# A change to a kernel

A Trainium2 kernel in Tile for eight cores. Each change is traced through the code before it is run; then its result is given, and at the end why.

## The inputs

From the reference program:

~~~python
D_MODEL = 2048
BATCH = 1
SEQ = 512
DEPTH = 2
CHUNK = 64
N_MEM = 256
N_A_LAYERS = DEPTH // 2
N_B_LAYERS = DEPTH - N_A_LAYERS
D_RNN = 3 * D_MODEL // 4
RNN_BLOCK = 128
N_RNN_BLOCKS = D_RNN // RNN_BLOCK
CONV_WIDTH = 4
LRU_C = 8.0
SB_HEAD_DIM = 128
D_SB = 3 * D_MODEL // 4
N_SB_HEADS = D_SB // SB_HEAD_DIM
N_MEM_HEADS = 4
MEM_HEAD_DIM = 128
D_MEM = N_MEM_HEADS * MEM_HEAD_DIM
D_MIX = D_RNN + D_MEM
Q_BLOCK = 128
EPS = 1e-6
kernel_name = "yoco_rglru_stickbreaking_memory_trunk"
_drawn_inputs = setup_float32
def setup_float32(seed: int = 0) -> dict:
    key = jax.random.key(0)
    ks = jax.random.split(key, 24)
    f32 = jnp.float32
    def normal(k, shape, scale):
        return jax.random.normal(k, shape, f32) * scale
    def gain(k, shape):
        return 1.0 + 0.02 * jax.random.normal(k, shape, f32)
    a_pow = jax.random.uniform(ks[13], (N_A_LAYERS, D_RNN), f32, 0.9, 0.999)
    s = a_pow ** (1.0 / LRU_C)
    lru_lambda = jnp.log(s) - jnp.log1p(-s)
    return {
        "x": normal(ks[0], (BATCH, SEQ, D_MODEL), 1.0),
        "mem": normal(ks[1], (BATCH, N_MEM, D_MODEL), 1.0),
        "mem_norm": gain(ks[2], (D_MODEL,)),
        "w_mem_kv": normal(ks[3], (DEPTH, D_MODEL, 2 * D_MEM), D_MODEL ** -0.5),
        "norm_a": gain(ks[4], (N_A_LAYERS, D_MODEL)),
        "w_in_a": normal(ks[5], (N_A_LAYERS, D_MODEL, 2 * D_RNN + 2 * D_MEM), D_MODEL ** -0.5),
        "conv_w": normal(ks[6], (N_A_LAYERS, CONV_WIDTH, D_RNN), CONV_WIDTH ** -0.5),
        "conv_b": normal(ks[7], (N_A_LAYERS, D_RNN), 0.01),
        "w_rec_gate": normal(ks[8], (N_A_LAYERS, N_RNN_BLOCKS, RNN_BLOCK, RNN_BLOCK), RNN_BLOCK ** -0.5),
        "b_rec_gate": normal(ks[9], (N_A_LAYERS, D_RNN), 0.01),
        "w_in_gate": normal(ks[10], (N_A_LAYERS, N_RNN_BLOCKS, RNN_BLOCK, RNN_BLOCK), RNN_BLOCK ** -0.5),
        "b_in_gate": normal(ks[11], (N_A_LAYERS, D_RNN), 0.01),
        "lru_lambda": lru_lambda,
        "w_out_a": normal(ks[12], (N_A_LAYERS, D_MIX, D_MODEL), D_MIX ** -0.5),
        "kv_norm": gain(ks[14], (D_MODEL,)),
        "w_kv": normal(ks[15], (D_MODEL, 2 * D_SB), D_MODEL ** -0.5),
        "norm_b": gain(ks[16], (N_B_LAYERS, D_MODEL)),
        "w_in_b": normal(ks[17], (N_B_LAYERS, D_MODEL, 2 * D_SB + 2 * D_MEM), D_MODEL ** -0.5),
        "w_out_b": normal(ks[18], (N_B_LAYERS, D_SB + D_MEM, D_MODEL), (D_SB + D_MEM) ** -0.5),
        "final_norm": gain(ks[19], (D_MODEL,)),
    }
def setup_float32(seed=0):
    import zlib
    import numpy as np
    out = dict(_drawn_inputs(seed))
    spreads = {}
    factors = {'mem_norm': 8.0,
     'norm_a': 6.601,
     'b_rec_gate': 8.0,
     'b_in_gate': 8.0,
     'kv_norm': 8.0,
     'norm_b': 8.0,
     'final_norm': 2.916}
    for name, (base, spread) in spreads.items():
        noise = np.random.default_rng([zlib.crc32(name.encode()), seed]).standard_normal(out[name].shape)
        drawn = base * np.exp(spread * noise) if base else spread * noise
        out[name] = __import__('jax').numpy.asarray(drawn.astype(out[name].dtype))
    for name, factor in factors.items():
        out[name] = (out[name] * factor).astype(out[name].dtype)
    return out
def setup_inputs():
    return {k: jnp.asarray(v).astype(jnp.bfloat16) for k, v in setup_float32(0).items()}
~~~

## The kernel

This version passes the check below.

~~~python
import ml_dtypes
import numpy as np
import concourse.bass as bass
import concourse.tile as tile
from concourse import mybir
BF = mybir.dt.bfloat16
F32 = mybir.dt.float32
H = mybir.dt.float16
ALU = mybir.AluOpType
AF = mybir.ActivationFunctionType
AX = mybir.AxisListType
D = 2048
EPS = 1e-6
SCALE = 128 ** -0.5
ALL8 = ("core_a", "core_b", "hbm")
CH = [(0, 256), (256, 256)]
GRP = [[0, 1], [2], [3]]
def input_shard_spec():
    return {
        "w_mem_kv": ("core_a", None, ("core_b", "hbm")),
        "w_out_a": (None, None, ALL8),
        "w_out_b": (None, None, ALL8),
        "final_norm": (ALL8,),
    }
def kernel(tc, ins, outs):
    nc = tc.nc
    with (
        tc.sbuf_pool(name="per", bufs=1) as per,
        tc.sbuf_pool(name="wk", bufs=2) as wk,
        tc.psum_pool(name="ps", bufs=2) as ps,
    ):
        E = mybir.EngineType
        with tc.manual_schedule(engines={E.PE, E.Activation, E.DVE, E.Pool, E.SP}):
            body(tc, nc, ins, outs[0], per, wk, ps)
def run(g):
    for _ in g:
        pass
def weave(main, bg):
    main, bg = iter(main), iter(bg)
    budget = 0
    done = False
    for w in main:
        budget -= w
        while budget <= 0 and not done:
            n = next(bg, None)
            if n is None:
                done = True
            else:
                budget += n
    if not done:
        run(bg)
def chain(*gs):
    for g in gs:
        yield from g
def body(tc, nc, ins, out, per, wk, ps):
    V, S, G, PE = nc.vector, nc.scalar, nc.gpsimd, nc.tensor
    def P(shape, dt, name):
        return per.tile(shape, dt, name=name)
    def acc(name):
        return ps.tile([128, 2, 256], F32, name=name, tag="acc", bufs=2)
    def misc(shape, dt, name):
        return ps.tile(shape, dt, name=name, tag="misc", bufs=2)
    def obank(name):
        return ps.tile([128, 2, 128], F32, name=name, tag="oo", bufs=2)
    def tp(shape, name, dt=H):
        return ps.tile(shape, dt, name=name, tag="tp", bufs=2)
    pid = nc.sync.partition_id()
    hi = pid // 6
    off_x = nc.sync.snap(pid * 256 + hi * 1536)
    off_g = nc.sync.snap(pid * 256 + hi * 512 + 1536)
    off_k = nc.sync.snap(pid % 6 * 256)
    off_v = nc.sync.snap(off_k + 1536)
    off_b = nc.sync.snap(pid % 6 * 2)
    off_d = nc.sync.snap(pid * 256)
    off_s = nc.sync.snap(pid * 128)
    par = PE.snap(PE.partition_id() % 2)
    eye = np.eye(128, dtype=np.float32)
    later = np.where(np.arange(128)[None, :] >= np.arange(128)[:, None], -1e20, 0.0)
    cbt = nc.inline_tensor(np.concatenate([eye, later], axis=1).astype(ml_dtypes.bfloat16), "cbt")
    sel = np.zeros((8, 128, 4), np.float32)
    for r in range(8):
        rec = 1.0 if r < 6 else 0.0
        sel[r, :, 0] = -rec / 16.0
        sel[r, :, 1] = (1.0 - rec) * 0.5
        sel[r, :, 2] = rec * -0.5
    selt = nc.inline_tensor(sel.reshape(1024, 4), "selt")
    consts = P([128, 256], BF, "consts")
    S.dma_start(out=consts[:], in_=cbt[:, :])
    ident, nmask = consts[:, 0:128], consts[:, 128:256]
    selc = P([128, 4], F32, "selc")
    def nat(name):
        return wk.tile([128, D], BF, name=name, tag="nat", bufs=4)
    def W(name):
        return P([128, 16, 256], BF, name)
    def kview(ap):
        return ap.rearrange("(k p) n -> p k n", p=128)
    last = []
    def load(dst, src):
        i = nc.sync.dma_start(out=dst, in_=src)
        if len(last) >= 4:
            tc.add_manual_dep(i.ins, last[-4].ins.name,
                              mybir.DependencyInfo(mybir.DependencyClass.Sync, mybir.DependencyReason.DATA),
                              reason="keep the DMA queues short")
        last.append(i)
    def load_w(w, view, step=4):
        for k in range(0, 16, step):
            load(w[:, k:k + step, :], view[:, k:k + step, :])
    def load_t(t, view):
        for j in range(2):
            load(t[:, 1024 * j:1024 * j + 1024], view[:, 1024 * j:1024 * j + 1024])
    xf, mf = ins["x"][0], ins["mem"][0]
    wmk = wk.tile([128, 16, 256], BF, name="wmk", tag="wmk", bufs=1)
    wax, wag, woa = W("wax"), W("wag"), W("woa")
    raw = {n: W(n) for n in ("wkk", "wkv", "wbq", "wbg")}
    wkk, wkv, wbq, wbg = (raw[n][:].bitcast(H) for n in ("wkk", "wkv", "wbq", "wbg"))
    xo = P([128, 4, 256], BF, "xo")
    wri = P([128, 2, 2, 128], BF, "wri")
    fg = P([128, 256], BF, "fg")
    pt = P([128, 128], BF, "pt")
    ptb = P([16, 128], BF, "ptb")
    V.memset(pt[:], 0.0)
    for i, n in enumerate(["norm_a", "mem_norm", "kv_norm", "norm_b"]):
        v = ins[n][0] if len(ins[n].shape) == 2 else ins[n][:]
        S.dma_start(out=pt[16 * i:16 * i + 16, :], in_=v.rearrange("(k p) -> k p", p=128))
    mt = [nat(f"mt{i}") for i in range(2)]
    xt = [nat(f"xt{i}") for i in range(2)]
    wmv = kview(ins["w_mem_kv"][0])
    wia = kview(ins["w_in_a"][0])
    load(mt[0][:, 0:1024], mf[0:128, 0:1024])
    load(mt[1][:, 0:1024], mf[128:256, 0:1024])
    load(mt[0][:, 1024:2048], mf[0:128, 1024:2048])
    load(mt[1][:, 1024:2048], mf[128:256, 1024:2048])
    load_w(wmk, wmv)
    for i in range(2):
        load_t(xt[i], xf[128 * i:128 * i + 128, :])
    row = 0
    for w in range(4):
        nc.sync.dma_start(out=ptb[row:row + 2, :],
                          in_=ins["conv_w"][0, w, bass.ds(off_k, 256)].rearrange("(u p) -> u p", u=2))
        row += 2
    for n in ["conv_b", "b_rec_gate", "b_in_gate", "lru_lambda"]:
        nc.sync.dma_start(out=ptb[row:row + 2, :],
                          in_=ins[n][0, bass.ds(off_k, 256)].rearrange("(u p) -> u p", u=2))
        row += 2
    load_w(wax, wia[:, :, bass.ds(off_x, 256)])
    nc.sync.dma_start(out=selc[:], in_=selt[bass.ds(off_s, 128), :])
    nc.sync.dma_start(out=wri[:, 0], in_=ins["w_rec_gate"][0, bass.ds(off_b, 2)].rearrange("u p n -> p u n"))
    nc.sync.dma_start(out=wri[:, 1], in_=ins["w_in_gate"][0, bass.ds(off_b, 2)].rearrange("u p n -> p u n"))
    load_w(wag, wia[:, :, bass.ds(off_g, 256)])
    for i in range(2, 4):
        xt.append(nat(f"xt{i}"))
        load_t(xt[i], xf[128 * i:128 * i + 128, :])
    kvv = kview(ins["w_kv"][:, :])
    wib = kview(ins["w_in_b"][0])
    load_w(raw["wkk"], kvv[:, :, bass.ds(off_k, 256)])
    load_w(woa, kview(ins["w_out_a"][0]))
    load(xo[:], xf[:, bass.ds(off_d, 256)].rearrange("(a p) n -> p a n", p=128))
    load_w(raw["wbq"], wib[:, :, bass.ds(off_x, 256)])
    load_w(raw["wkv"], kvv[:, :, bass.ds(off_v, 256)])
    load_w(raw["wbg"], wib[:, :, bass.ds(off_g, 256)])
    load(fg[:], ins["final_norm"][:].partition_broadcast(128))
    identh = P([128, 128], H, "identh")
    ident32 = P([128, 128], F32, "ident32")
    ones32 = P([128, 128], F32, "ones32")
    ones1 = P([128, 1], BF, "ones1")
    mhalf = P([128, 2], F32, "mhalf")
    V.memset(ones32[:], 1.0)
    V.memset(ones1[:], 1.0)
    V.memset(mhalf[:], -0.5)
    V.tensor_copy(out=ident32[:], in_=ident)
    V.tensor_copy(out=identh[:], in_=ident)
    GA, GM, GK, GB, CW, CB, BR, LAM = 0, 16, 32, 48, 64, 72, 74, 78
    prm_ps = tp([128, 64], "prm_ps", BF)
    PE.transpose(prm_ps[:], pt[0:64, :], ident[0:64, 0:64])
    prm = P([128, 128], F32, "prm")
    V.tensor_copy(out=prm[:, 0:64], in_=prm_ps[:])
    hb = P([128, 4], F32, "hb")
    lam = prm[:, LAM:LAM + 2]
    la1, la2, sp = P([128, 2], F32, "la1"), P([128, 2], F32, "la2"), P([128, 2], F32, "sp")
    c1, c2 = P([128, 2], F32, "c1"), P([128, 2], F32, "c2")
    cdg = P([128, 8, 128], BF, "cdg")
    def lru_params():
        t = tp([128, 16], "prm_ps2", BF)
        PE.transpose(t[:], ptb[:], ident[0:16, 0:16])
        V.tensor_copy(out=prm[:, 64:80], in_=t[:])
        S.activation(la1[:], lam, AF.Abs)
        S.activation(la2[:], la1[:], AF.Exp, scale=-1.0)
        S.activation(la1[:], la2[:], AF.Ln, bias=1.0)
        V.tensor_scalar(hb[:], prm[:, BR:BR + 4], 0.5, None, op0=ALU.mult)
        V.tensor_scalar(sp[:], lam, -1.0, 0.0, op0=ALU.mult, op1=ALU.max)
        for i in range(8):
            V.tensor_scalar(cdg[:, i, :], ident, prm[:, CW + i:CW + i + 1], None, op0=ALU.mult)
        V.tensor_add(sp[:], sp[:], la1[:])
        V.tensor_scalar(c1[:], sp[:], -8.0, None, op0=ALU.mult)
        V.tensor_scalar(c2[:], sp[:], -4.0, None, op0=ALU.mult)
    kvall = P([128, 8, 512], H, "kvall")
    yall = [P([128, 8, 2 * n], H, f"yall{c}") for c, (_, n) in enumerate(CH)]
    hall = [P([128, 8, 2 * n + 2 * (n // 128)], H, f"hall{c}") for c, (_, n) in enumerate(CH)]
    shared = [kvall] + yall + hall
    def half(t, g):
        f = t[:].rearrange("p r n -> p (r n)")
        w = t.shape[1] * t.shape[2] // 2
        return f[:, w * g:w * g + w].rearrange("p (r n) -> p r n", r=8)
    ydst = [yall[0][:], half(yall[1], 0), half(yall[1], 1)]
    fdst = [hall[0][:], half(hall[1], 0), half(hall[1], 1)]
    def split(dst, src):
        d = dst.rearrange("p (t s) -> p t s", s=2)
        V.tensor_scalar(d[:, :, 0], src, 1.0 / D, None, op0=ALU.mult)
        V.scalar_tensor_tensor(d[:, :, 1], src, 1.0 / D, d[:, :, 0], op0=ALU.mult, op1=ALU.subtract)
    def rstd_of(ssq, n, name, scale=1.0):
        ms = wk.tile([128, 2], F32, name=f"ms_{name}", tag="ms")
        rs = P([128, 2], F32, f"rs_{name}")
        V.tensor_scalar(ms[:, 0:n], ssq, scale, EPS, op0=ALU.mult, op1=ALU.add)
        G.tensor_tensor(rs[:, 0:n], ms[:, 0:n], mhalf[:, 0:n], op=ALU.pow)
        return rs
    def rows(rs, nt, name):
        dg = wk.tile([128, 2, 128], F32, name=f"dg{name}", tag="sq")
        rp = misc([128, 256], F32, f"rp{name}")
        for t in range(nt):
            V.tensor_scalar(dg[:, t, :], ident32[:], rs[:, t:t + 1], None, op0=ALU.mult)
            PE.matmul(rp[:, 128 * t:128 * t + 128], lhsT=ones32[:], rhs=dg[:, t, :], start=True, stop=True)
        R = wk.tile([128, 256], F32, name=f"R{name}", tag="R")
        S.activation(R[:, 0:128 * nt], rp[:, 0:128 * nt], AF.Copy)
        return R
    def sumsq(tiles, name):
        ssq = wk.tile([128, 2], F32, name=f"ssq_{name}", tag="ssq")
        d0 = wk.tile([128, D], BF, name=f"dump0_{name}", tag="tr")
        S.activation(d0[:], tiles[0][:], AF.Square, accum_out=ssq[:, 0:1])
        d1 = wk.tile([128, D], BF, name=f"dump1_{name}", tag="tr")
        V.scalar_tensor_tensor(d1[:], tiles[1][:], 1.0, tiles[1][:], op0=ALU.mult, op1=ALU.mult,
                               accum_out=ssq[:, 1:2])
        return rstd_of(ssq[:], 2, name, 1.0 / D)
    def transposes(tiles, gain, dst, name):
        for k0 in range(0, 16, 4):
            t = tp([128, 4, 256], f"tp_{name}{k0}", BF)
            for k in range(4):
                for i in range(2):
                    PE.transpose(t[:, k, 128 * i:128 * i + 128],
                                 tiles[i][:, 128 * (k0 + k):128 * (k0 + k) + 128], ident)
                yield 1
            for k in range(4):
                gcol = prm[:, gain + k0 + k:gain + k0 + k + 1]
                if k0 % 8:
                    S.activation(dst[:, k0 + k, :], t[:, k, :], AF.Copy, scale=gcol)
                else:
                    V.tensor_scalar(dst[:, k0 + k, :], t[:, k, :], gcol, None, op0=ALU.mult)
    def proj(a, w, src, n):
        for u in range(2):
            for k in range(16):
                PE.matmul(a[:, u, 0:n], lhsT=w[:, k, 128 * u:128 * u + 128], rhs=src(k),
                          start=(k == 0), stop=(k == 15))
                yield 1
    def mem_attend(qs, layer, name, res):
        sc = []
        for u in range(2):
            s = misc([128, 2, 256], F32, f"ms_{name}{u}")
            for t in range(2):
                PE.matmul(s[:, t, :], lhsT=qs[u][:, 128 * t:128 * t + 128],
                          rhs=kvall[:, bass.ds(par + 4 * layer, 1), 256 * u:256 * u + 256].rearrange("p a n -> p (a n)"),
                          start=True, stop=True)
            sc.append(s)
        yield 4
        ps_ = []
        for u in range(2):
            mx = wk.tile([128, 2], F32, name=f"mx_{name}{u}", tag="mx")
            V.tensor_reduce(mx[:], sc[u][:], axis=AX.X, op=ALU.max)
            V.tensor_scalar(mx[:], mx[:], -SCALE, None, op0=ALU.mult)
            p = wk.tile([128, 2, 256], H, name=f"p_{name}{u}", tag="p")
            l = wk.tile([128, 2], F32, name=f"l_{name}{u}", tag="l")
            for t in range(2):
                S.activation(p[:, t, :], sc[u][:, t, :], AF.Exp, bias=mx[:, t:t + 1], scale=SCALE,
                             accum_out=l[:, t:t + 1])
            ps_.append((p, l))
        yield 12
        for u in range(2):
            p, l = ps_[u]
            V.reciprocal(l[:], l[:])
            for t in range(2):
                V.tensor_scalar(p[:, t, :], p[:, t, :], l[:, t:t + 1], None, op0=ALU.mult)
        yield 6
        for u in range(2):
            p, l = ps_[u]
            pT = tp([128, 2, 256], f"pT_{name}{u}")
            for t in range(2):
                for m in range(2):
                    PE.transpose(pT[:, m, 128 * t:128 * t + 128], p[:, t, 128 * m:128 * m + 128], identh)
            pTs = wk.tile([128, 2, 256], H, name=f"pTs_{name}{u}", tag="pTs")
            V.tensor_copy(out=pTs[:], in_=pT[:])
            res.append(pTs)
        yield 8
    with tc.collective(
        replica_groups=[list(range(8))], shared_outs=[t[:] for t in shared], sems=5 + 2 * len(GRP)
    ) as cc:
        free = list(cc.sems)
        def gather(dst, src):
            s = free.pop(0)
            inc = cc.remote_dma_broadcast_einops(dst, src, remote_sem=s, repeat="R p f -> S p R f")
            return lambda: cc.wait_inc(s, inc, acquire=[dst])
        mT = wk.tile([128, 16, 256], H, name="mT", tag="uT")
        run(transposes(mt, GM, mT, "m"))
        rm = rows(sumsq(mt, "m"), 2, "m")
        am = acc("am")
        run(proj(am, wmk, lambda k: mT[:, k, :], 256))
        kvo = P([128, 512], H, "kvo")
        for u in range(2):
            V.tensor_mul(kvo[:, 256 * u:256 * u + 256], am[:, u, :], rm[:])
        wob = wk.tile([128, 16, 256], BF, name="wob", tag="wmk", bufs=1)
        load_w(wob, kview(ins["w_out_b"][0]))
        got_kv = gather(kvall[:], kvo[:])
        vms = P([128, 2, 2, 2, 128], H, "vms")
        def mem_values(layer):
            t = tp([128, 2, 2, 128], f"vt{layer}")
            for u in range(2):
                for m in range(2):
                    PE.transpose(t[:, u, m, :],
                                 kvall[:, bass.ds(par + 4 * layer + 2, 1), 256 * u + 128 * m:256 * u + 128 * m + 128]
                                 .rearrange("p a n -> p (a n)"), identh)
            V.tensor_scalar(vms[:, layer], t[:], selc[:, 1:2], None, op0=ALU.mult)
        xh = P([128, 2, 3 + 512], H, "xh")
        V.memset(xh[:, :, 0:3], 0.0)
        hprev = [None, None]
        ctx = [dict() for _ in CH]
        def a_in(c):
            t0, n = CH[c]
            d = ctx[c]
            uT = wk.tile([128, 16, 256], H, name=f"uT{c}", tag="uT")
            yield from transposes(xt[2 * c:2 * c + 2], GA, uT, f"x{c}")
            R = d["R"] = rows(sumsq(xt[2 * c:2 * c + 2], f"x{c}"), 2, f"x{c}")
            ax = acc(f"ax{c}")
            yield from proj(ax, wax, lambda k: uT[:, k, :], n)
            for u in range(2):
                V.tensor_mul(xh[:, u, 3 + t0:3 + t0 + n], ax[:, u, :], R[:])
            ag = acc(f"ag{c}")
            yield from proj(ag, wag, lambda k: uT[:, k, :], n)
            gr = wk.tile([128, 2, 256], F32, name=f"gra{c}", tag="gr")
            for u in range(2):
                V.tensor_mul(gr[:, u, :], ag[:, u, :], R[:])
            d["gr"] = gr
        def a_chain(c):
            t0, n = CH[c]
            d = ctx[c]
            xc = wk.tile([128, 2, 256], H, name=f"xc{c}", tag="xc")
            for u in range(2):
                cv = misc([128, 256], F32, f"cv{c}{u}")
                for w in range(4):
                    PE.matmul(cv[:], lhsT=cdg[:, 2 * w + u, :], rhs=xh[:, u, t0 + w:t0 + w + n],
                              start=(w == 0), stop=(w == 3))
                V.tensor_scalar(xc[:, u, :], cv[:], prm[:, CB + u:CB + u + 1], None, op0=ALU.add)
            yield 8
            tr = wk.tile([128, 2, 2, 256], F32, name=f"tr{c}", tag="tr")
            for u in range(2):
                gt = misc([128, 2, 256], F32, f"gt{c}{u}")
                for q in range(2):
                    PE.matmul(gt[:, q, :], lhsT=wri[:, q, u, :], rhs=xc[:, u, :], start=True, stop=True)
                for q in range(2):
                    S.activation(tr[:, q, u, :], gt[:, q, :], AF.Tanh, bias=hb[:, 2 * q + u:2 * q + u + 1], scale=0.5)
            yield 8
            aa = wk.tile([128, 2, 256], F32, name=f"aa{c}", tag="aa")
            a2 = wk.tile([128, 2, 256], F32, name=f"a2{c}", tag="a2")
            th = wk.tile([128, 2, 256], F32, name=f"th{c}", tag="th")
            for u in range(2):
                S.activation(aa[:, u, :], tr[:, 0, u, :], AF.Exp, bias=c2[:, u:u + 1], scale=c2[:, u:u + 1])
                S.activation(th[:, u, :], tr[:, 0, u, :], AF.Tanh, bias=c2[:, u:u + 1], scale=c2[:, u:u + 1])
            ix = tr[:, 1]
            V.scalar_tensor_tensor(ix, tr[:, 1], 1.0, xc[:], op0=ALU.add, op1=ALU.mult)
            V.tensor_mul(a2[:], aa[:], aa[:])
            V.scalar_tensor_tensor(a2[:], a2[:], 1.0, th[:], op0=ALU.add, op1=ALU.mult)
            yield 6
            if c == 0:
                got_kv()
                mem_values(0)
            pTs = []
            yield from mem_attend([xh[:, u, 3 + t0:3 + t0 + n] for u in range(2)], 0, f"a{c}", pTs)
            gr = d["gr"]
            tg = wk.tile([128, 2, 256], F32, name=f"tg{c}", tag="tg")
            S.activation(tg[:], gr[:], AF.Tanh, scale=0.5)
            V.scalar_tensor_tensor(tg[:], tg[:], 1.0, gr[:], op0=ALU.add, op1=ALU.mult)
            S.activation(a2[:], a2[:], AF.Sqrt, scale=selc[:, 0:1])
            V.tensor_mul(ix, ix, a2[:])
            hh = P([128, 2, 256], F32, f"hh{c}")
            for u in range(2):
                init = 0.0 if c == 0 else hprev[u]
                V.tensor_tensor_scan(hh[:, u, :], aa[:, u, :], tr[:, 1, u, :], init, op0=ALU.mult, op1=ALU.add)
                hprev[u] = hh[:, u, n - 1:n]
            yield 4
            yy = wk.tile([128, 2, 256], H, name=f"yy{c}", tag="yy")
            for u in range(2):
                om = misc([128, 256], F32, f"om{c}{u}")
                for m in range(2):
                    PE.matmul(om[:], lhsT=vms[:, 0, u, m, :], rhs=pTs[u][:, m, :], start=(m == 0), stop=(m == 1))
                V.tensor_add(th[:, u, :], om[:], hh[:, u, :])
            V.tensor_mul(yy[:], th[:], tg[:])
            d["got_y"] = gather(yall[c][:], yy[:].rearrange("p u n -> p (u n)"))
        hms = []
        def out_a(c):
            t0, n = CH[c]
            nt = n // 128
            ctx[c]["got_y"]()
            ah = acc(f"ah{c}")
            for j in range(2):
                for t in range(nt):
                    PE.matmul(ah[:, j, 128 * t:128 * t + 128], lhsT=xo[:, t0 // 128 + t, 128 * j:128 * j + 128],
                              rhs=ident, start=(t == 0), stop=False)
                for k in range(16):
                    r, u = k // 2, k % 2
                    PE.matmul(ah[:, j, :], lhsT=woa[:, k, 128 * j:128 * j + 128],
                              rhs=yall[c][:, r, n * u:n * u + n], start=False, stop=(k == 15))
                    yield 1
            hm = P([128, 2 * n + 2 * nt], H, f"hm{c}")
            sq = wk.tile([128, 2, 256], BF, name=f"sq{c}", tag="sq")
            S.activation(sq[:], ah[:], AF.Square)
            V.tensor_copy(out=hm[:, 0:2 * n], in_=ah[:].rearrange("p u n -> p (u n)"))
            pss = misc([128, 2], F32, f"pss{c}")
            for t in range(nt):
                for j in range(2):
                    PE.matmul(pss[:, t:t + 1], lhsT=sq[:, j, 128 * t:128 * t + 128], rhs=ones1[:],
                              start=(j == 0), stop=(j == 1))
            split(hm[:, 2 * n:], pss[:, 0:nt])
            ctx[c]["got_h"] = gather(hall[c][:], hm[:])
            hms.append(hm)
        kT = P([128, 2, 512], H, "kT")
        vv = [P([128, 256], H, f"vv{j}") for j in range(4)]
        def fold(n, w, col, eng, ks=range(16)):
            for k in ks:
                eng.tensor_scalar(w[:, k, :], raw[n][:, k, :], prm[:, col + k:col + k + 1], None, op0=ALU.mult)
        def hk(c):
            n = CH[c][1]
            return lambda k: hall[c][:, k // 2, n * (k % 2):n * (k % 2) + n]
        def b_rows(c):
            n = CH[c][1]
            d = ctx[c]
            ss = wk.tile([128, 2], F32, name=f"ss{c}", tag="ss")
            V.tensor_reduce(ss[:], hall[c][:, :, 2 * n:].rearrange("p r (t s) -> p t r s", s=2), axis=AX.XY, op=ALU.add)
            rs = rstd_of(ss[:], 2, f"b{c}")
            d["R"] = rows(rs, 2, f"b{c}")
            vsc = wk.tile([128, 2], F32, name=f"vsc{c}", tag="vsc")
            V.tensor_scalar(vsc[:], rs[:], selc[:, 2:3], None, op0=ALU.mult)
            d["vsc"] = vsc
        def b_qk(c, first=None):
            t0, n = CH[c]
            d = ctx[c]
            ak = acc(f"ak{c}")
            yield from proj(ak, wkk, hk(c), n)
            if first:
                first()
            for u in range(2):
                V.tensor_mul(kT[:, u, t0:t0 + n], ak[:, u, :], d["R"][:])
            qT = d["qT"] = wk.tile([128, 2, 256], H, name=f"qT{c}", tag="qT")
            aq = acc(f"aq{c}")
            yield from proj(aq, wbq, hk(c), n)
            for u in range(2):
                V.tensor_mul(qT[:, u, :], aq[:, u, :], d["R"][:])
        def b_vg(c):
            t0, n = CH[c]
            d = ctx[c]
            av = acc(f"av{c}")
            for t in range(n // 128):
                for k in range(16):
                    PE.matmul(av[:, t, :], lhsT=hk(c)(k)[:, 128 * t:128 * t + 128], rhs=wkv[:, k, :],
                              start=(k == 0), stop=(k == 15))
                    yield 1
                S.activation(vv[t0 // 128 + t][:], av[:, t, :], AF.Copy, scale=d["vsc"][:, t:t + 1])
            ag = acc(f"bg{c}")
            yield from proj(ag, wbg, hk(c), n)
            gr = wk.tile([128, 2, 256], F32, name=f"gr{c}", tag="gr")
            for u in range(2):
                V.tensor_mul(gr[:, u, :], ag[:, u, :], d["R"][:])
            tg = wk.tile([128, 2, 256], F32, name=f"tgb{c}", tag="tg")
            S.activation(tg[:], gr[:], AF.Tanh, scale=0.5)
            V.scalar_tensor_tensor(gr[:], tg[:], 1.0, gr[:], op0=ALU.add, op1=ALU.mult)
            d["gr"] = gr
        def stick_z(c, t, u):
            d = ctx[c]
            i = CH[c][0] // 128 + t
            nk = 128 * (i + 1)
            z = misc([128, 512], F32, f"z{c}{u}{t}")
            PE.matmul(z[:, 0:nk], lhsT=d["qT"][:, u, 128 * t:128 * t + 128], rhs=kT[:, u, 0:nk], start=True, stop=False)
            PE.matmul(z[:, nk - 128:nk], lhsT=ident, rhs=nmask, start=False, stop=True)
            kp = wk.tile([128, 512], F32, name=f"kp{c}{u}{t}", tag="a2")
            S.activation(kp[:, 0:nk], z[:, 0:nk], AF.Sigmoid, scale=-SCALE)
            return kp
        def stick_w(c, t, u, kp):
            i = CH[c][0] // 128 + t
            nk = 128 * (i + 1)
            sc = wk.tile([128, 513], F32, name=f"sc{c}{u}{t}", tag="th")
            V.memset(sc[:, nk:nk + 1], 1.0)
            V.tensor_tensor_scan(sc[:, nk - 1::-1], kp[:, nk - 1::-1], kp[:, nk - 1::-1], 1.0,
                                 op0=ALU.mult, op1=ALU.min)
            wq = wk.tile([128, 512], H, name=f"wq{c}{u}{t}", tag="sq")
            V.scalar_tensor_tensor(wq[:, 0:nk], kp[:, 0:nk], 1.0, sc[:, 1:nk + 1], op0=ALU.subtract, op1=ALU.mult)
            return wq
        def stick_t(c, t, u, wq):
            i = CH[c][0] // 128 + t
            wt = tp([128, 4, 128], f"wt{c}{u}{t}")
            for j in range(i + 1):
                PE.transpose(wt[:, j, :], wq[:, 128 * j:128 * j + 128], identh)
            ws = wk.tile([128, 4, 128], H, name=f"ws{c}{u}{t}", tag="xc")
            S.activation(ws[:, 0:i + 1, :], wt[:, 0:i + 1, :], AF.Copy)
            return ws
        def stick_pv(c, t, u, ws, pTs):
            d = ctx[c]
            i = CH[c][0] // 128 + t
            if u == 0:
                d[f"oo{t}"] = obank(f"oo{c}{t}")
            oo = d[f"oo{t}"]
            for m in range(2):
                PE.matmul(oo[:, u, :], lhsT=vms[:, 1, u, m, :], rhs=pTs[u][:, m, 128 * t:128 * t + 128],
                          start=(m == 0), stop=False)
            for j in range(i + 1):
                PE.matmul(oo[:, u, :], lhsT=vv[j][:, 128 * u:128 * u + 128], rhs=ws[:, j, :],
                          start=False, stop=(j == i))
        sent = []
        def send_y(c, t, yy, off, last_t):
            d = ctx[c]
            if c == 1:
                yy, off = wk.tile([128, 2, 128], H, name=f"yb{t + 2}", tag="yyt"), 0
            V.tensor_mul(yy[:, :, off:off + 128], d[f"oo{t}"][:], d["gr"][:, :, 128 * t:128 * t + 128])
            if last_t:
                g = len(sent)
                sent.append(gather(ydst[g], yy[:].rearrange("p u n -> p (u n)")))
        def b_chain(c, wait_v):
            pTs = []
            d = ctx[c]
            items = [(t, u) for t in range(2) for u in range(2)]
            yield from mem_attend([d["qT"][:, u, :] for u in range(2)], 1, f"b{c}", pTs)
            kp = {0: stick_z(c, *items[0])}
            yield 4
            yy = wk.tile([128, 2, 256], H, name="yb0", tag="yy") if c == 0 else None
            for i, (t, u) in enumerate(items):
                if i + 1 < 4:
                    kp[i + 1] = stick_z(c, *items[i + 1])
                wq = stick_w(c, t, u, kp[i])
                yield 8 + 2 * c
                if i == 3:
                    send_y(c, 0, yy, 0, c == 1)
                ws = stick_t(c, t, u, wq)
                yield 4
                stick_pv(c, t, u, ws, pTs)
            send_y(c, 1, yy, 128, True)
        def out_b(g):
            sent[g]()
            ts = GRP[g]
            nt = len(ts)
            n = 128 * nt
            src = ydst[g]
            ab = acc(f"ab{g}")
            fm = P([128, 258 * nt], H, f"fm{g}")
            sf = wk.tile([128, 2], F32, name=f"sfl{g}", tag="l")
            for a, t in enumerate(ts):
                c = t // 2
                off = 128 * (t % 2)
                for j in range(2):
                    PE.matmul(ab[:, a, 128 * j:128 * j + 128], lhsT=hms[c][:, 256 * j + off:256 * j + off + 128],
                              rhs=ident, start=(j == 0), stop=False)
                for k in range(16):
                    r, u = k // 2, k % 2
                    PE.matmul(ab[:, a, :], lhsT=src[:, r, n * u + 128 * a:n * u + 128 * a + 128], rhs=wob[:, k, :],
                              start=False, stop=(k == 15))
                    yield 1
                sq = wk.tile([128, 256], BF, name=f"sqf{g}{t}", tag="sqf")
                S.activation(sq[:], ab[:, a, :], AF.Square, accum_out=sf[:, a:a + 1])
                V.tensor_mul(fm[:, 256 * a:256 * a + 256], ab[:, a, :], fg[:])
            split(fm[:, 256 * nt:], sf[:, 0:nt])
            ctx[0][f"got_f{g}"] = gather(fdst[g], fm[:])
        def final(g):
            ctx[0][f"got_f{g}"]()
            ts = GRP[g]
            nt = len(ts)
            hc = fdst[g]
            ss = wk.tile([128, 2], F32, name=f"sf{g}", tag="ss")
            V.tensor_reduce(ss[:, 0:nt], hc[:, :, 256 * nt:].rearrange("p r (t s) -> p t r s", s=2), axis=AX.XY, op=ALU.add)
            rs = rstd_of(ss[:, 0:nt], nt, f"f{g}")
            for a, t in enumerate(ts):
                ot = wk.tile([128, 8, 256], BF, name=f"ot{t}", tag="nat", bufs=4)
                for e in range(2):
                    o, i = ot[:, 4 * e:4 * e + 4, :], hc[:, 4 * e:4 * e + 4, 256 * a:256 * a + 256]
                    if e:
                        S.activation(o, i, AF.Copy, scale=rs[:, a:a + 1])
                    else:
                        V.tensor_scalar(o, i, rs[:, a:a + 1], None, op0=ALU.mult)
                    nc.sync.dma_start(out=out[0, 128 * t:128 * t + 128, 1024 * e:1024 * e + 1024],
                                      in_=o.rearrange("p r n -> p (r n)"))
        run(a_in(0))
        lru_params()
        weave(a_in(1), a_chain(0))
        def folds(n, w, col, engs):
            for k in range(16):
                fold(n, w, col, engs[k % len(engs)], [k])
        def a1_then():
            yield from a_chain(1)
        def folding(n, w, col, eng):
            for k in range(16):
                fold(n, w, col, eng, [k])
                yield 1
        folds("wkk", wkk, GK, [V])
        weave(out_a(0), a_chain(1))
        folds("wbq", wbq, GB, [G])
        mem_values(1)
        ctx[0]["got_h"]()
        def first0():
            b_rows(0)
        run(b_qk(0, first0))
        folds("wkv", wkv, GK, [V])
        run(out_a(1))
        folds("wbg", wbg, GB, [V, G])
        def wait_h1():
            ctx[1]["got_h"]()
            yield 0
        weave(chain(b_vg(0), wait_h1(), b_qk(1, lambda: b_rows(1))), b_chain(0, None))
        weave(chain(b_vg(1), out_b(0)), b_chain(1, None))
        final(0)
        for g in range(1, 3):
            run(out_b(g))
        for g in range(1, 3):
            final(g)
~~~

## The check

Each version is built for the chip and then run in the instruction-level simulator with its race detector on. The run must end, and the outputs must be finite and agree with the reference within bounds. A version can fail by a data race, a semaphore race, a deadlock, NaN or inf, wrong values, a read of memory that it has not written, or a refusal by the build. The simulator fills memory that was never written with NaN and refuses most reads of bytes that still belong to an earlier tile. Tile gives a tile its slot at its first write; tiles of one tag take their slots in the order in which the code first writes them, while other ready work may be reordered; a deadlock over slots is found when the kernel is built.

## Change 1, to the kernel above

~~~diff
--- before.py
+++ after.py
@@ -35,23 +35,43 @@
 def run(g):
     for _ in g:
         pass
-def weave(main, bg):
-    main, bg = iter(main), iter(bg)
-    budget = 0
-    done = False
-    for w in main:
-        budget -= w
-        while budget <= 0 and not done:
-            n = next(bg, None)
-            if n is None:
-                done = True
-            else:
-                budget += n
-    if not done:
-        run(bg)
-def chain(*gs):
-    for g in gs:
-        yield from g
+class Weaver:
+    def __init__(self):
+        self.bgs = []
+    def spawn(self, g):
+        self.bgs.append([g, 0])
+    def step(self, b):
+        if callable(b[1]):
+            assert b[1]()
+            b[1] = 0
+        n = next(b[0], None)
+        if n is None:
+            self.bgs.remove(b)
+            return False
+        b[1] = n if callable(n) else b[1] + n
+        return True
+    def tick(self, w):
+        for b in list(self.bgs):
+            if callable(b[1]):
+                if not b[1]():
+                    continue
+                b[1] = 0
+            b[1] -= w
+            while not callable(b[1]) and b[1] <= 0 and self.step(b):
+                pass
+    def join(self, g):
+        for b in list(self.bgs):
+            if b[0] is g:
+                while self.step(b):
+                    pass
+    def main(self, g):
+        for w in g:
+            self.tick(w)
+def hook(g, n, fn):
+    for i, w in enumerate(g):
+        yield w
+        if i + 1 == n:
+            fn()
 def body(tc, nc, ins, out, per, wk, ps):
     V, S, G, PE = nc.vector, nc.scalar, nc.gpsimd, nc.tensor
     def P(shape, dt, name):
@@ -73,6 +93,7 @@
     off_b = nc.sync.snap(pid % 6 * 2)
     off_d = nc.sync.snap(pid * 256)
     off_s = nc.sync.snap(pid * 128)
+    off_ks = S.snap(S.partition_id() % 6 * 256)
     par = PE.snap(PE.partition_id() % 2)
     eye = np.eye(128, dtype=np.float32)
     later = np.where(np.arange(128)[None, :] >= np.arange(128)[:, None], -1e20, 0.0)
@@ -122,6 +143,13 @@
     for i, n in enumerate(["norm_a", "mem_norm", "kv_norm", "norm_b"]):
         v = ins[n][0] if len(ins[n].shape) == 2 else ins[n][:]
         S.dma_start(out=pt[16 * i:16 * i + 16, :], in_=v.rearrange("(k p) -> k p", p=128))
+    for u in range(2):
+        S.dma_start(out=ptb[4 * u:4 * u + 4, :], in_=ins["conv_w"][0, :, bass.ds(off_ks + 128 * u, 128)])
+    row = 8
+    for n in ["conv_b", "b_rec_gate", "b_in_gate", "lru_lambda"]:
+        S.dma_start(out=ptb[row:row + 2, :],
+                    in_=ins[n][0, bass.ds(off_ks, 256)].rearrange("(u p) -> u p", u=2))
+        row += 2
     mt = [nat(f"mt{i}") for i in range(2)]
     xt = [nat(f"xt{i}") for i in range(2)]
     wmv = kview(ins["w_mem_kv"][0])
@@ -133,15 +161,6 @@
     load_w(wmk, wmv)
     for i in range(2):
         load_t(xt[i], xf[128 * i:128 * i + 128, :])
-    row = 0
-    for w in range(4):
-        nc.sync.dma_start(out=ptb[row:row + 2, :],
-                          in_=ins["conv_w"][0, w, bass.ds(off_k, 256)].rearrange("(u p) -> u p", u=2))
-        row += 2
-    for n in ["conv_b", "b_rec_gate", "b_in_gate", "lru_lambda"]:
-        nc.sync.dma_start(out=ptb[row:row + 2, :],
-                          in_=ins[n][0, bass.ds(off_k, 256)].rearrange("(u p) -> u p", u=2))
-        row += 2
     load_w(wax, wia[:, :, bass.ds(off_x, 256)])
     nc.sync.dma_start(out=selc[:], in_=selt[bass.ds(off_s, 128), :])
     nc.sync.dma_start(out=wri[:, 0], in_=ins["w_rec_gate"][0, bass.ds(off_b, 2)].rearrange("u p n -> p u n"))
@@ -224,15 +243,17 @@
         return R
     def sumsq(tiles, name):
         ssq = wk.tile([128, 2], F32, name=f"ssq_{name}", tag="ssq")
-        d0 = wk.tile([128, D], BF, name=f"dump0_{name}", tag="tr")
-        S.activation(d0[:], tiles[0][:], AF.Square, accum_out=ssq[:, 0:1])
-        d1 = wk.tile([128, D], BF, name=f"dump1_{name}", tag="tr")
-        V.scalar_tensor_tensor(d1[:], tiles[1][:], 1.0, tiles[1][:], op0=ALU.mult, op1=ALU.mult,
-                               accum_out=ssq[:, 1:2])
+        for i in range(2):
+            d0 = wk.tile([128, D], BF, name=f"dump{i}_{name}", tag="tr")
+            if i == 0 or name == "m":
+                S.activation(d0[:], tiles[i][:], AF.Square, accum_out=ssq[:, i:i + 1])
+            else:
+                V.scalar_tensor_tensor(d0[:], tiles[i][:], 1.0, tiles[i][:], op0=ALU.mult, op1=ALU.mult,
+                                       accum_out=ssq[:, i:i + 1])
         return rstd_of(ssq[:], 2, name, 1.0 / D)
     def transposes(tiles, gain, dst, name):
         for k0 in range(0, 16, 4):
-            t = tp([128, 4, 256], f"tp_{name}{k0}", BF)
+            t = ps.tile([128, 4, 256], BF, name=f"tp_{name}{k0}", tag="oo" if k0 % 8 else "tp", bufs=2)
             for k in range(4):
                 for i in range(2):
                     PE.transpose(t[:, k, 128 * i:128 * i + 128],
@@ -298,9 +319,23 @@
             return lambda: cc.wait_inc(s, inc, acquire=[dst])
         mT = wk.tile([128, 16, 256], H, name="mT", tag="uT")
         run(transposes(mt, GM, mT, "m"))
-        rm = rows(sumsq(mt, "m"), 2, "m")
+        uTs = [None, None]
+        Rs = {}
+        W_ = Weaver()
+        def x_in(c):
+            uTs[c] = wk.tile([128, 16, 256], H, name=f"uT{c}", tag="uT")
+            yield from transposes(xt[2 * c:2 * c + 2], GA, uTs[c], f"x{c}")
+        def setR(key, tiles):
+            rs = sumsq(tiles, key)
+            Rs[key] = lambda: rows(rs, 2, key)
+        setR("m", mt)
         am = acc("am")
-        run(proj(am, wmk, lambda k: mT[:, k, :], 256))
+        def late_rm():
+            Rs["m"] = Rs["m"]()
+        W_.spawn(x_in0 := x_in(0))
+        W_.main(hook(proj(am, wmk, lambda k: mT[:, k, :], 256), 24, late_rm))
+        W_.join(x_in0)
+        rm = Rs["m"]
         kvo = P([128, 512], H, "kvo")
         for u in range(2):
             V.tensor_mul(kvo[:, 256 * u:256 * u + 256], am[:, u, :], rm[:])
@@ -320,22 +355,23 @@
         V.memset(xh[:, :, 0:3], 0.0)
         hprev = [None, None]
         ctx = [dict() for _ in CH]
-        def a_in(c):
-            t0, n = CH[c]
-            d = ctx[c]
-            uT = wk.tile([128, 16, 256], H, name=f"uT{c}", tag="uT")
-            yield from transposes(xt[2 * c:2 * c + 2], GA, uT, f"x{c}")
-            R = d["R"] = rows(sumsq(xt[2 * c:2 * c + 2], f"x{c}"), 2, f"x{c}")
+        def a_x(c):
+            t0, n = CH[c]
             ax = acc(f"ax{c}")
-            yield from proj(ax, wax, lambda k: uT[:, k, :], n)
-            for u in range(2):
-                V.tensor_mul(xh[:, u, 3 + t0:3 + t0 + n], ax[:, u, :], R[:])
+            def late():
+                ctx[c]["R"] = Rs[f"x{c}"]()
+            yield from hook(proj(ax, wax, lambda k: uTs[c][:, k, :], n), 24, late)
+            for u in range(2):
+                V.tensor_mul(xh[:, u, 3 + t0:3 + t0 + n], ax[:, u, :], ctx[c]["R"][:])
+        def a_g(c):
+            t0, n = CH[c]
+            d = ctx[c]
             ag = acc(f"ag{c}")
-            yield from proj(ag, wag, lambda k: uT[:, k, :], n)
+            yield from proj(ag, wag, lambda k: uTs[c][:, k, :], n)
             gr = wk.tile([128, 2, 256], F32, name=f"gra{c}", tag="gr")
             for u in range(2):
-                V.tensor_mul(gr[:, u, :], ag[:, u, :], R[:])
-            d["gr"] = gr
+                V.tensor_mul(gr[:, u, :], ag[:, u, :], d["R"][:])
+            d["gr"] = d["gra"] = gr
         def a_chain(c):
             t0, n = CH[c]
             d = ctx[c]
@@ -343,7 +379,7 @@
             for u in range(2):
                 cv = misc([128, 256], F32, f"cv{c}{u}")
                 for w in range(4):
-                    PE.matmul(cv[:], lhsT=cdg[:, 2 * w + u, :], rhs=xh[:, u, t0 + w:t0 + w + n],
+                    PE.matmul(cv[:], lhsT=cdg[:, 4 * u + w, :], rhs=xh[:, u, t0 + w:t0 + w + n],
                               start=(w == 0), stop=(w == 3))
                 V.tensor_scalar(xc[:, u, :], cv[:], prm[:, CB + u:CB + u + 1], None, op0=ALU.add)
             yield 8
@@ -370,6 +406,7 @@
                 got_kv()
                 mem_values(0)
             pTs = []
+            yield lambda: "gr" in d
             yield from mem_attend([xh[:, u, 3 + t0:3 + t0 + n] for u in range(2)], 0, f"a{c}", pTs)
             gr = d["gr"]
             tg = wk.tile([128, 2, 256], F32, name=f"tg{c}", tag="tg")
@@ -383,6 +420,7 @@
                 V.tensor_tensor_scan(hh[:, u, :], aa[:, u, :], tr[:, 1, u, :], init, op0=ALU.mult, op1=ALU.add)
                 hprev[u] = hh[:, u, n - 1:n]
             yield 4
+            d["yy"] = True
             yy = wk.tile([128, 2, 256], H, name=f"yy{c}", tag="yy")
             for u in range(2):
                 om = misc([128, 256], F32, f"om{c}{u}")
@@ -395,7 +433,6 @@
         def out_a(c):
             t0, n = CH[c]
             nt = n // 128
-            ctx[c]["got_y"]()
             ah = acc(f"ah{c}")
             for j in range(2):
                 for t in range(nt):
@@ -436,21 +473,22 @@
             vsc = wk.tile([128, 2], F32, name=f"vsc{c}", tag="vsc")
             V.tensor_scalar(vsc[:], rs[:], selc[:, 2:3], None, op0=ALU.mult)
             d["vsc"] = vsc
-        def b_qk(c, first=None):
+        def b_k(c):
             t0, n = CH[c]
             d = ctx[c]
             ak = acc(f"ak{c}")
-            yield from proj(ak, wkk, hk(c), n)
-            if first:
-                first()
+            yield from hook(proj(ak, wkk, hk(c), n), 20, lambda: b_rows(c))
             for u in range(2):
                 V.tensor_mul(kT[:, u, t0:t0 + n], ak[:, u, :], d["R"][:])
+        def b_q(c):
+            t0, n = CH[c]
+            d = ctx[c]
             qT = d["qT"] = wk.tile([128, 2, 256], H, name=f"qT{c}", tag="qT")
             aq = acc(f"aq{c}")
             yield from proj(aq, wbq, hk(c), n)
             for u in range(2):
                 V.tensor_mul(qT[:, u, :], aq[:, u, :], d["R"][:])
-        def b_vg(c):
+        def b_v(c):
             t0, n = CH[c]
             d = ctx[c]
             av = acc(f"av{c}")
@@ -460,6 +498,10 @@
                               start=(k == 0), stop=(k == 15))
                     yield 1
                 S.activation(vv[t0 // 128 + t][:], av[:, t, :], AF.Copy, scale=d["vsc"][:, t:t + 1])
+            d["v"] = True
+        def b_g(c):
+            t0, n = CH[c]
+            d = ctx[c]
             ag = acc(f"bg{c}")
             yield from proj(ag, wbg, hk(c), n)
             gr = wk.tile([128, 2, 256], F32, name=f"gr{c}", tag="gr")
@@ -532,9 +574,12 @@
                 wq = stick_w(c, t, u, kp[i])
                 yield 8 + 2 * c
                 if i == 3:
+                    yield lambda: d["gr"] is not d["gra"]
                     send_y(c, 0, yy, 0, c == 1)
                 ws = stick_t(c, t, u, wq)
                 yield 4
+                if i == 0:
+                    yield lambda: "v" in d
                 stick_pv(c, t, u, ws, pTs)
             send_y(c, 1, yy, 128, True)
         def out_b(g):
@@ -580,34 +625,56 @@
                         V.tensor_scalar(o, i, rs[:, a:a + 1], None, op0=ALU.mult)
                     nc.sync.dma_start(out=out[0, 128 * t:128 * t + 128, 1024 * e:1024 * e + 1024],
                                       in_=o.rearrange("p r n -> p (r n)"))
-        run(a_in(0))
+        def do(fn):
+            fn()
+            yield 0
+        def folding(n, w, col, eng, ks, step):
+            for k in ks:
+                fold(n, w, col, eng, [k])
+                yield step
         lru_params()
-        weave(a_in(1), a_chain(0))
-        def folds(n, w, col, engs):
-            for k in range(16):
-                fold(n, w, col, engs[k % len(engs)], [k])
-        def a1_then():
-            yield from a_chain(1)
-        def folding(n, w, col, eng):
-            for k in range(16):
-                fold(n, w, col, eng, [k])
-                yield 1
-        folds("wkk", wkk, GK, [V])
-        weave(out_a(0), a_chain(1))
-        folds("wbq", wbq, GB, [G])
+        setR("x0", xt[0:2])
+        W_.main(a_x(0))
+        A0, A1 = a_chain(0), a_chain(1)
+        W_.spawn(A0)
+        W_.main(a_g(0))
+        W_.main(x_in(1))
+        setR("x1", xt[2:4])
+        W_.main(a_x(1))
+        W_.spawn(A1)
+        fK = folding("wkk", wkk, GK, V, range(16), 2)
+        W_.spawn(fK)
+        W_.main(a_g(1))
+        W_.join(A0)
+        ctx[0]["got_y"]()
+        run(folding("wbq", wbq, GB, G, range(8), 0))
+        W_.main(out_a(0))
+        W_.join(A1)
+        W_.join(fK)
         mem_values(1)
         ctx[0]["got_h"]()
-        def first0():
-            b_rows(0)
-        run(b_qk(0, first0))
-        folds("wkv", wkv, GK, [V])
-        run(out_a(1))
-        folds("wbg", wbg, GB, [V, G])
-        def wait_h1():
-            ctx[1]["got_h"]()
-            yield 0
-        weave(chain(b_vg(0), wait_h1(), b_qk(1, lambda: b_rows(1))), b_chain(0, None))
-        weave(chain(b_vg(1), out_b(0)), b_chain(1, None))
+        W_.main(b_k(0))
+        run(folding("wbq", wbq, GB, V, range(8, 16), 0))
+        W_.main(b_q(0))
+        B0, B1 = b_chain(0, None), b_chain(1, None)
+        W_.spawn(B0)
+        ctx[1]["got_y"]()
+        fV = folding("wkv", wkv, GK, V, range(16), 2)
+        W_.spawn(fV)
+        W_.main(out_a(1))
+        W_.join(fV)
+        run(folding("wbg", wbg, GB, G, range(16), 0))
+        W_.main(b_v(0))
+        W_.main(b_g(0))
+        ctx[1]["got_h"]()
+        W_.main(b_k(1))
+        W_.main(b_q(1))
+        W_.join(B0)
+        W_.spawn(B1)
+        W_.main(b_v(1))
+        W_.main(out_b(0))
+        W_.main(b_g(1))
+        W_.join(B1)
         final(0)
         for g in range(1, 3):
             run(out_b(g))
~~~

### Trace

1. Hunks in order.
   - `weave`/`chain` become `Weaver` and `hook`: emission order only.
   - `off_ks` is a snapped register value on the Activation queue.
   - The `ptb` loads move from SP to Activation, with conv rows as 4u+w; shapes [4,128] and [2,128].
   - `sumsq` gives the second dump of "m" to ScalarE; tag "tr".
   - `transposes` alternates the PSUM tags "tp" and "oo".
   - `x_in` and `setR` split `a_in`, and `late_rm` defers the `rows` call of "m"; tags "uT", "R", "sq", misc.
   - `a_x` and `a_g` replace the rest of `a_in`; the `cdg` index becomes 4u+w.
   - `a_chain` gains a condition on "gr", and `out_a` loses its `got_y`.
   - `b_qk` and `b_vg` split in two; `b_chain` gains two conditions.
   - The driver is reordered.

2. `ptb` and `off_ks`. `S.dma_start(out=ptb[4 * u:4 * u + 4, :]` for u=0,1 fills rows 0–7. The row=8 loop fills 8–9, 10–11, 12–13 and 14–15. All 16 rows are written before `PE.transpose(t[:], ptb[:], ...)`. Transposed, they land in `prm` 64–79: CB=72, BR=74–77 and LAM=78 still match. Conv tap w of block u is column 64+4u+w, so `cdg[:, 4u+w]` holds it, and the matmul reads `cdg[:, 4 * u + w, :]`. The highest element read is 1280+128+128=1536, which equals D_RNN. The values agree with the old pairing 2w+u.

3. PSUM space. Acc, misc, oo and tp have two slots each. The transpose tile is 4·256·2 = 2048 bytes, one bank; the `obank` tile used less but already took a bank. Eight banks, so nothing grows. The Trainium skill's PSUM page says a first matmul clears bits over its whole bank and quadrants. Each open group has a bank of its own among the interleaved streams, and groups within a bank are finished one after another, so interleaving `x_in(0)` with `proj(am)` clears nothing that is still accumulating.

4. Weaver arithmetic. `spawn` starts at 0; the first tick gives -1 and steps; a yield of 8 leaves 7; the next step is at tick 8. A callable parks the stream until it is true. `join` asserts the condition. Main generators yield only numbers, so `b[1] -= w` is safe. At `join(A0)` and `join(A1)`, "gr" is set by the completed `a_g`. At `join(B0)`, `b_v(0)` and `b_g(0)` are done; at `join(B1)`, `b_v(1)` and `b_g(1)` are done. No assertion can fire.

5. Could a misc slot wait close a cycle? `mem_attend` writes two misc tiles, yields 4, and only then emits their Exp reads. A `rows` call inside that window would put a PE write behind an unreleased slot, while ScalarE's `R` copy, queued earlier than the Exp, waits for PE. That would deadlock, so each window is placed.
   - A0: cv at tick 1 of `a_g(0)`, gt at 8, aa at 16, `got_kv` at 22, then parked on "gr". `gr` is set after tick 32. Scores are at 33, Exp at 36, normalise at 48, pT at 54, scan at 62, gather at 66. Ticks 33–48 are `x_in(1)`, which allocates no misc. `rows` for x1 comes after tick 72, when A0 has ended.
   - A1: spawned at `a_g(1)`, parked at 22, scores at tick 33 (first of `out_a(0)`), Exp at 36, scan block at 62. `pss0` comes after tick 64. Clear.
   - B0: scores at tick 1 of `out_a(1)`, Exp at 4; `pss1` after 32.
   - B1: scores at tick 1 of `b_v(1)`, Exp at 4; no misc from the main stream.
   The cv, gt, z and om tiles are read by instructions emitted in the same step, so no other window exists.

6. The "tp"/"oo" holds. A transpose tile is written over four ticks and then read. During `x_in(1)` (33–48), A0 emits no pT until 54, and `mem_values(0)` was at 22. `x_in(0)` runs beside `am` only, with `late_rm` using misc. The first `obank` tile is written in B0, long after. oo00 and oo01 fill both slots until `send_y`, whose multiply is emitted before B1 asks for oo10.

7. The "tr" tag. At tick 8 A0 writes `tr0`, which lives until the scan at 62. `setR("x1")` after tick 48 writes two dumps while `tr0` holds one slot. Does the second dump stall for ever? It needs the slot of the first dump, freed by a ScalarE Square already queued; slots come from those free at first write. It therefore progresses.

8. Tags "uT", "R", "gr". mT and uT0 fill two slots; uT1 waits for mT, whose last reader is `proj(am)`, already emitted. Rx1 needs Rm, read by the `kvo` multiplies beforehand; Rb0 needs Rx0, last read in `a_g(0)`; Rb1 needs Rx1, last read in `a_g(1)`. `gr0` in `b_g(0)` needs gra0, last read by A0, joined. All releases precede the new writes.

9. Tags "l" and "sq". `sfl0` is written after 16 ticks of `out_b(0)`, B1 tick 48, while B1's `l` tiles were last read at 16. B0's held `wq` leaves one "sq" slot for `dg` at `b_rows(1)`; B0 in any case resumes at the first tick of `b_k(1)` and finishes at its fourth, before hook 20.

10. B0's conditions. Item 0 reaches "v" at tick 46; `b_v(0)` ends after 64, so `stick_pv` at 65 sees `vv[0]` and `vv[1]` written. Item 3 reaches its condition at 96; `gr0` is set on the following resume, and `send_y(0)` at 97 reads the new `gr`, not `gra`. `oo0` is complete then.

11. Waits removed and moved. `out_a` lost `ctx[c]["got_y"]()`. The driver calls `ctx[0]["got_y"]()` before `W_.main(out_a(0))` and `ctx[1]["got_y"]()` before `W_.main(out_a(1))`. Each comes after its gather was emitted, through `join(A0)` and `join(A1)`. `got_h(0)` precedes `b_k(0)`; `got_h(1)` precedes `b_k(1)`. `sent[0]` exists by `join(B0)`. Gathers are kv, y0, h0, y1, h1, three yb and three f: 11 semaphores, as `5 + 2 * len(GRP)` gives. Each is popped once, in one order on every core, and no wait precedes its send.

12. Folds. `wkk`: `join(fK)` before `b_k(0)`. `wbq`: 0–7 on Pool, 8–15 on VectorE, both before `b_q(0)`. `wkv`: `join(fV)` before `b_v(0)`. `wbg`: Pool before `b_g(0)`. All operands are SBUF, so Pool touches no PSUM.

13. SP loads. `xt2` and `xt3` wait for mt0 and mt1, released by transposes and `sumsq`, neither of which needs a later load: `wmk` and `wax` precede them. `wob` waits for `wmk` and stays last. No cycle.

14. Weighing. The riskiest place is the misc hold in `mem_attend` against the late `rows` calls. It is closed by the counts of 24 and 20 in `hook`, which fall outside every score-to-Exp window. The read of `d["gr"]` is closed by `yield lambda: d["gr"] is not d["gra"]`. No fault was found; the forecast is a pass, with remaining doubt in unprinted builder behaviour around slots.

Verdict before the run: it passes the check (chance of passing: 83 in 100).

### Result

The version passed the check.

## Why change 1 passed

A near version read memory that it had not written, or went out of bounds:

~~~text
concourse.bass_interp.WorkerFailure: Worker process crashed during simulation: 1 (exit code 1), 2 (exit code 1), 3 (exit code 1), 4 (exit code 1), 5 (exit code 1), 6 (exit code 1), 7 (exit code 1), 8 (exit code 1)
Worker 1 raised ValueError: ptb_126: access pattern [[256, 4], [1, 256]] at element offset 0, with 2-byte elements, spans bytes [0, 512) of each partition, counted from the tensor's first byte there, but the tensor's bytes there are [0, 256). On trn2 a run past the end does not wrap into the next partition: it lands on whatever is allocated after the tensor in the same one. Keep the access inside the tensor, or allocate one tensor that covers the whole range
[cut]
~~~

From that version to this one:

~~~diff
--- before.py
+++ after.py
@@ -144,6 +144,6 @@
         v = ins[n][0] if len(ins[n].shape) == 2 else ins[n][:]
         S.dma_start(out=pt[16 * i:16 * i + 16, :], in_=v.rearrange("(k p) -> k p", p=128))
-    S.dma_start(out=ptb[0:8, :].rearrange("(w u) p -> w u p", u=2),
-                in_=ins["conv_w"][0, :, bass.ds(off_ks, 256)].rearrange("w (u p) -> w u p", u=2))
+    for u in range(2):
+        S.dma_start(out=ptb[4 * u:4 * u + 4, :], in_=ins["conv_w"][0, :, bass.ds(off_ks + 128 * u, 128)])
     row = 8
     for n in ["conv_b", "b_rec_gate", "b_in_gate", "lru_lambda"]:
@@ -380,5 +380,5 @@
                 cv = misc([128, 256], F32, f"cv{c}{u}")
                 for w in range(4):
-                    PE.matmul(cv[:], lhsT=cdg[:, 2 * w + u, :], rhs=xh[:, u, t0 + w:t0 + w + n],
+                    PE.matmul(cv[:], lhsT=cdg[:, 4 * u + w, :], rhs=xh[:, u, t0 + w:t0 + w + n],
                               start=(w == 0), stop=(w == 3))
                 V.tensor_scalar(xc[:, u, :], cv[:], prm[:, CB + u:CB + u + 1], None, op0=ALU.add)
~~~

The near version broke in the load of the `conv_w` rows, which it had merged into one DMA on the Activation queue. `ptb` has shape [16, 128] in bf16, so each partition holds 128 · 2 = 256 bytes. The near version's destination was `ptb[0:8, :].rearrange("(w u) p -> w u p", u=2)`. Its `u` dimension steps a whole row of 128 elements, yet it is not dim 0. The message shows the resulting pattern, [[256, 4], [1, 256]]: 512 bytes in each partition where 256 exist. The deciding rule stands in the Trainium skill's DMA page: the SBUF side of a DMA takes its partition from dim 0 only. The page and the message both say that a run past the row does not wrap.

The line that keeps it right is `ptb[4 * u:4 * u + 4, :]` inside `for u in range(2)`. Each DMA steps one row in dim 0 and covers 128 elements, exactly 256 bytes.

The row order then becomes 4u+w, so the reader had to follow: `cdg[:, 4 * u + w, :]` replaces `2 * w + u`. Had it stayed, the first tap and block would still agree, but (w=0, u=1) would read row 1, tap 1 of block 0 (not run). The old kernel loaded one tap at a time into `ptb[row:row + 2, :]`, which also kept rows in dim 0.

On a chip. No chip run of this version is shown, and a pass in the simulator leaves that open.

The trace in hindsight. The forecast was right. Step 2 decided it: it follows all 16 rows of `ptb`, the columns 72, 74 and 78, and the pairing with `cdg`. It does not test the destination's pattern against the 256-byte row, which is where the near version broke; the shapes that step 1 lists do fit. Recounted: 1280+128+128=1536, ticks 8, 16, 22, 36, 48, 54, 62 and 66 for the first chain, 65, 96 and 97 for `B0`, and 11 semaphores. The result settles the doubt of step 14 about slots for this build, and step 7's question about the second dump.

To carry over. When several small row loads into SBUF are merged into one DMA, check that the SBUF side steps partitions in dim 0 alone and stays inside one row's bytes. If the row order changes to allow this, follow the new order to every reader.
